# A change to a kernel

A Trainium2 kernel in Tile for eight cores. Each change is traced through the code before it is run; then its result is given, and at the end why.

## The inputs

From the reference program:

~~~python
D_MODEL = 1024
BATCH = 1
SEQ = 1024
DEPTH = 1
D_RG = D_MODEL
RG_BLOCK_W = 256
RG_BLOCKS = D_RG // RG_BLOCK_W
CONV_W = 4
RG_C = 8.0
HG_EXPAND = 128
HG_HEADS = D_MODEL // HG_EXPAND
HG_DK = HG_EXPAND
HG_DV = D_MODEL // HG_HEADS
HG_CHUNK = 32
F_MIN = 1e-30
D_FF = 4 * D_MODEL
NORM_EPS = 1e-6
SPLIT_SIZES = (D_RG, D_RG, HG_HEADS * HG_DK, HG_HEADS * HG_DK, HG_HEADS * HG_DV, HG_HEADS * HG_DV, D_MODEL, D_MODEL)
D_IN = sum(SPLIT_SIZES)
SPLIT_POINTS = tuple(np.cumsum(SPLIT_SIZES)[:-1].tolist())
kernel_name = 'hybrid_rglru_hgrn2_gated_trunk'
_drawn_inputs = setup_float32
def setup_float32(seed: int = 0) -> dict:
    key = jax.random.key(0)
    ks = jax.random.split(key, 20)
    f32 = jnp.float32
    nrm = lambda k, shape, scale: jax.random.normal(k, shape, f32) * scale
    a_c = jax.random.uniform(ks[10], (DEPTH, D_RG), f32, minval=0.9, maxval=0.999)
    a0 = a_c ** (1.0 / RG_C)
    lam = jnp.log(a0) - jnp.log1p(-a0)
    return {
        'x': jax.random.normal(ks[0], (BATCH, SEQ, D_MODEL), f32),
        'lb_logits': nrm(ks[1], (DEPTH, HG_HEADS * HG_DK), 0.1),
        'norm_mix': 1.0 + nrm(ks[2], (DEPTH, D_MODEL), 0.02),
        'w_in': nrm(ks[3], (DEPTH, D_MODEL, D_IN), D_MODEL ** -0.5),
        'conv_w': nrm(ks[4], (DEPTH, CONV_W, D_RG), CONV_W ** -0.5),
        'conv_b': nrm(ks[5], (DEPTH, D_RG), 0.02),
        'w_r': nrm(ks[6], (DEPTH, RG_BLOCKS, RG_BLOCK_W, RG_BLOCK_W), RG_BLOCK_W ** -0.5),
        'b_r': nrm(ks[7], (DEPTH, D_RG), 0.02),
        'w_i': nrm(ks[8], (DEPTH, RG_BLOCKS, RG_BLOCK_W, RG_BLOCK_W), RG_BLOCK_W ** -0.5),
        'b_i': nrm(ks[9], (DEPTH, D_RG), 0.02),
        'lam': lam,
        'hg_norm': 1.0 + nrm(ks[11], (DEPTH, HG_DV), 0.02),
        'w_out': nrm(ks[12], (DEPTH, D_MODEL, D_MODEL), D_MODEL ** -0.5),
        'norm_mlp': 1.0 + nrm(ks[13], (DEPTH, D_MODEL), 0.02),
        'w_up': nrm(ks[14], (DEPTH, D_MODEL, D_FF), D_MODEL ** -0.5),
        'w_down': nrm(ks[15], (DEPTH, D_FF, D_MODEL), D_FF ** -0.5),
        'norm_final': 1.0 + nrm(ks[16], (D_MODEL,), 0.02),
    }
def setup_float32(seed=0):
    import zlib
    import numpy as np
    out = dict(_drawn_inputs(seed))
    spreads = {}
    factors = {'norm_mix': 4.769,
     'b_r': 49.143,
     'b_i': 40.889,
     'hg_norm': 21.941,
     'norm_mlp': 13.672,
     'norm_final': 8.175,
     'conv_b': 4.785}
    for name, (base, spread) in spreads.items():
        noise = np.random.default_rng([zlib.crc32(name.encode()), seed]).standard_normal(out[name].shape)
        drawn = base * np.exp(spread * noise) if base else spread * noise
        out[name] = __import__('jax').numpy.asarray(drawn.astype(out[name].dtype))
    for name, factor in factors.items():
        out[name] = (out[name] * factor).astype(out[name].dtype)
    return out
def setup_inputs():
    return {k: jnp.asarray(v).astype(jnp.bfloat16) for k, v in setup_float32(0).items()}
~~~

## The kernel

This version passes the check below.

~~~python
import contextlib
import numpy as np
import concourse.bass as bass
import concourse.tile as tile
from concourse import mybir
from concourse.kernels.custom_comms import mesh
from concourse.libnrt import PhysicalAddress
from concourse.replica_groups import get_dma_mask_from_physical, logical_to_physical_core_id
BF = mybir.dt.bfloat16
F32 = mybir.dt.float32
U8 = mybir.dt.uint8
ACTF = mybir.ActivationFunctionType
OP = mybir.AluOpType
WDN_ORDER = [0, 1, 4, 3, 2, 6, 5, 7]
GROUPS = [list(range(8))]
CORES = ("core_a", "core_b", "hbm")
PARTS = [(0, 80, [(0, 0, 0, 64), (64, 1, 0, 16)]), (80, 48, [(0, 1, 16, 48)])]
def input_shard_spec():
    return {
        "w_r": (None, ("core_a", "core_b"), None, "hbm"),
        "w_i": (None, ("core_a", "core_b"), None, "hbm"),
        "b_r": (None, CORES),
        "b_i": (None, CORES),
        "lam": (None, CORES),
        "conv_w": (None, None, CORES),
        "conv_b": (None, CORES),
    }
def route(arm, rank):
    dst = logical_to_physical_core_id(arm.logical - arm.logical % 8 + rank, arm.node_id_4)
    pa = PhysicalAddress.from_phys(dst, node_id=arm.node_id_4)
    return pa.pnc, pa.rid, get_dma_mask_from_physical(arm.pa.phys, dst)
def level_masks():
    m = np.zeros((128, 6, 32), np.float32)
    for p in range(128):
        s = p % 32
        for t in range(32):
            if s == t:
                m[p, 0, t] = 1
            for lv in range(5):
                h = 1 << lv
                if s // (2 * h) == t // (2 * h) and s % (2 * h) < h and t % (2 * h) >= h:
                    m[p, 1 + lv, t] = 1
    return m
def kernel(tc: tile.TileContext, ins: dict, outs: list) -> None:
    nc = tc.nc
    pid = nc.partition_id()
    x = ins["x"]
    w_in = ins["w_in"]
    masks_d = nc.inline_tensor(level_masks().reshape(128, 192), name="lvl_masks")
    own = pid * 128
    hb = pid % 2
    w_in_v = w_in[0].rearrange("(k p) n -> p k n", p=128)
    KB = 1024
    with (
        tc.sbuf_pool(name="cst", bufs=1) as cst,
        tc.sbuf_pool(name="tmp", bufs=1) as tmp,
        tc.sbuf_pool(name="sh", bufs=1) as sh,
        tc.sbuf_pool(name="wp", bufs=1) as wp,
        tc.sbuf_pool(name="ov", bufs=1) as ov,
        tc.psum_pool(name="ps", bufs=1) as ps,
    ):
        def mm(name, dt=F32, shape=(128, 512)):
            return ps.tile(list(shape), dt, name=name, tag="mm", bufs=3)
        def sc(name, dt=F32, shape=(128, 512)):
            return ps.tile(list(shape), dt, name=name, tag="sc", bufs=3)
        def tp(name, dt=BF, shape=(128, 512)):
            return ps.tile(list(shape), dt, name=name, tag="tp", bufs=2)
        def rpow(dst, src, nh):
            nc.gpsimd.tensor_scalar(dst, src, 1e-6, None, OP.add)
            nc.gpsimd.tensor_tensor(dst, dst, nh, OP.pow)
        wout = cst.tile([128, 8, 1024], BF, name="wout")
        xoT = cst.tile([128, 8, 2, 64], BF, name="xoT")
        ident = cst.tile([128, 128], BF, name="ident")
        pv = cst.tile([128, 48], F32, name="pv")
        csp = cst.tile([128, 2], F32, name="csp")
        neghalf = cst.tile([128, 4], F32, name="neghalf")
        onesm = cst.tile([128, 128], BF, name="onesm")
        zero = cst.tile([128, 1], F32, name="zero")
        eps = cst.tile([128, 1], F32, name="eps")
        pre = cst.tile([128, 1], F32, name="pre")
        masku = cst.tile([128, 6, 32], U8, name="masku")
        Pz = [cst.tile([128, 4, 128], BF, name=f"Pz{i}") for i in range(2)]
        y2 = [cst.tile([128, 8, 64], BF, name=f"y{i}") for i in range(2)]
        xt03 = ov.tile([128, 4, 1024], BF, name="xt03", offset=0)
        hown = ov.tile([128, 512], BF, name="hown", offset=8 * KB)
        hT0 = ov.tile([128, 8, 512], BF, name="hT0", offset=16 * KB)
        hT1 = ov.tile([128, 8, 512], BF, name="hT1", offset=56 * KB)
        cacc = [ov.tile([128, 512], F32, name=f"cacc{i}", offset=(24 + 2 * i) * KB) for i in range(2)]
        xc = ov.tile([128, 1024], BF, name="xc", offset=28 * KB)
        xcr = ov.tile([128, 1024], BF, name="xcr", offset=30 * KB)
        wts = {}
        o = 32 * KB
        for nm in ("f", "q", "v", "xa", "ga", "ma", "g", "mb"):
            wts[nm] = ov.tile([128, 8, 128], BF, name=f"w_{nm}", offset=o)
            o += 2 * KB
        wr = ov.tile([128, 2, 128], BF, name="wr", offset=50 * KB)
        wi = ov.tile([128, 2, 128], BF, name="wi", offset=50 * KB + 512)
        xo = ov.tile([128, 1024], BF, name="xo", offset=51 * KB)
        rows = ov.tile([48, 128], BF, name="rows", offset=53 * KB)
        rmix = ov.tile([8, 128], BF, name="rmix", offset=53 * KB + 512)
        lam = ov.tile([128, 1], BF, name="lam", offset=53 * KB + 512 + 256)
        warm = ov.tile([128, 512], BF, name="warm", offset=54 * KB)
        maskf = ov.tile([128, 6, 32], F32, name="maskf", offset=55 * KB)
        xs = sh.tile([128, 1027], BF, name="xs", offset=0)
        rg = 2080
        thr = sh.tile([128, 1024], F32, name="thr", offset=rg)
        tau = sh.tile([128, 1024], F32, name="tau", offset=rg + 4 * KB)
        thi = sh.tile([128, 1024], BF, name="thi", offset=rg + 8 * KB)
        hsb = sh.tile([128, 512], BF, name="hsb", offset=rg + 10 * KB)
        ix = sh.tile([128, 1024], BF, name="ix", offset=rg + 12 * KB)
        nc.vector.memset(warm[:], 0.0)
        nc.vector.memset(onesm[:], 1.0 / 1024.0)
        nc.vector.memset(eps[:], 1e-6)
        nc.vector.memset(zero[:], 0.0)
        nc.vector.memset(neghalf[:], -0.5)
        nc.vector.memset(rows[:], 0.0)
        nc.gpsimd.memset(ident[:], 0.0)
        nc.gpsimd.affine_select(ident[:], ident[:], pattern=[[-1, 128]], compare_op=OP.not_equal, fill=1.0,
                                base=0, channel_multiplier=1)
        nc.scalar.activation(pre[:], eps[:], ACTF.Softplus)
        row = lambda ap: ap.rearrange("(r p) -> r p", p=128)
        xts = [xt03[:, i, :] for i in range(4)]
        def ldx(i):
            nc.sync.dma_start(out=xts[i], in_=x[0, i * 128:(i + 1) * 128, :])
        def ldw(nm, seg):
            nc.sync.dma_start(out=wts[nm][:], in_=w_in_v[:, :, bass.ds(own + seg * 1024, 128)])
        after = mybir.DependencyInfo(mybir.DependencyClass.Sync, mybir.DependencyReason.DATA)
        flight = []
        def paced(out, in_, window=2):
            dma = nc.sync.dma_start(out=out, in_=in_)
            if len(flight) >= window:
                tc.add_manual_dep(dma.ins, flight[-window].ins.name, after, reason="few loads outstanding")
            flight.append(dma)
            return dma
        for i in range(4):
            ldx(i)
        nc.scalar.dma_start(out=lam[:], in_=ins["lam"][0].rearrange("(p o) -> p o", o=1))
        nc.scalar.dma_start(out=rmix[:], in_=row(ins["norm_mix"][0]))
        for r, nm in ((1, "b_r"), (2, "b_i"), (3, "hg_norm")):
            nc.gpsimd.dma_start(out=rows[r:r + 1, :], in_=row(ins[nm][0]))
        ldw("f", 3)
        ldw("q", 2)
        for hh in range(2):
            nc.sync.dma_start(out=xo[64 * hh:64 * hh + 64, :], in_=x[0, bass.ds(pid * 64 + hh * 512, 64), :])
        ldw("v", 4)
        ldw("xa", 0)
        paced(wts["ga"][:], w_in_v[:, :, bass.ds(own + 1024, 128)], 3)
        for half, o in ((0, hb * 128), (1, 128 - hb * 128)):
            nc.sync.dma_start(out=wr[:, half, :], in_=ins["w_r"][0, 0, bass.ds(o, 128), :])
            nc.sync.dma_start(out=wi[:, half, :], in_=ins["w_i"][0, 0, bass.ds(o, 128), :])
        wout_v = ins["w_out"][0].rearrange("(k p) n -> p k n", p=128)
        wup_v = ins["w_up"][0].rearrange("(k p) n -> p k n", p=128)
        wups = [wp.tile([128, 8, 512], BF, name=f"wup{i}", offset=8 * KB * i) for i in range(8)]
        for nm, seg in (("ma", 6), ("g", 5)):
            paced(wts[nm][:], w_in_v[:, :, bass.ds(own + seg * 1024, 128)], 3)
        def late_loads(behind):
            dma = paced(wts["mb"][:], w_in_v[:, :, bass.ds(own + 7 * 1024, 128)])
            tc.add_manual_dep(dma.ins, behind.ins.name, after, reason="behind the exchange")
            for i in range(4):
                paced(wout[:, :, i * 256:(i + 1) * 256], wout_v[:, :, i * 256:(i + 1) * 256], 3)
            for i in range(8):
                for j in range(2):
                    c = i * 512 + j * 256
                    paced(wups[i][:, :, j * 256:(j + 1) * 256], wup_v[:, :, c:c + 256])
        b_r, b_i, hgn = pv[:, 1:2], pv[:, 2:3], pv[:, 3:4]
        gmlp = pv[:, 24:32]
        dgf = cst.tile([128, 8, 128], BF, name="dgf")
        def params(lo, hi):
            pr = tp("pr", shape=(128, 48))
            nc.tensor.transpose(pr[:], rows[:], ident[0:48, 0:48])
            nc.vector.tensor_copy(pv[:, lo:hi], pr[:, lo:hi])
        def final_gain():
            for k in range(8):
                d = nc.gpsimd.tensor_scalar(dgf[:, k, :], ident[:], pv[:, 32 + k:33 + k], None, OP.mult)
                tc.add_manual_dep(d.ins, sent[1].ins.name, after, reason="behind the recurrence")
        def st_act(xt, c0=0, c1=1024):
            st = tmp.tile([128, 2], F32, name="st", bufs=8)
            junk = tmp.tile([128, 1024], BF, name="junk", tag="gs")
            nc.scalar.activation(junk[:, c0:c1], xt[:, c0:c1], ACTF.Square, scale=1.0 / 32.0,
                                 accum_out=st[:, 0:1])
            if c1 - c0 == 1024:
                nc.scalar.activation(st[:, 1:2], st[:, 0:1], ACTF.Identity, bias=eps[:])
            return st
        def st_dve(i, c0=0, c1=1024, add=None, between=None):
            st = tmp.tile([128, 2], F32, name="st", bufs=8)
            junk = tmp.tile([128, 1024], BF, name="junk", tag="junk")
            nc.vector.scalar_tensor_tensor(junk[:, c0:c1], xts[i][:, c0:c1], 1.0 / 1024.0, xts[i][:, c0:c1],
                                           OP.mult, OP.mult, accum_out=st[:, 0:1])
            if between:
                between()
            nc.vector.scalar_tensor_tensor(st[:, 1:2], st[:, 0:1], 1e-6, zero[:] if add is None else add[:, 0:1],
                                           OP.add, OP.add)
            return st
        def st_pow(st):
            nc.gpsimd.tensor_tensor(st[:, 1:2], st[:, 1:2], neghalf[:, 0:1], OP.pow)
        def st_diag(st):
            D = tmp.tile([128, 128], BF, name="D", bufs=4)
            nc.vector.tensor_scalar(D[:], ident[:], st[:, 1:2], None, OP.mult)
            return D
        def norm_trans(Ds, k, part):
            pt = (sc if k % 2 else mm)("pt", shape=(128, 256))
            for i in range(2):
                nc.tensor.matmul(pt[:, i * 128:(i + 1) * 128], lhsT=xts[2 * part + i][:, k * 128:(k + 1) * 128],
                                 rhs=Ds[i][:], start=True, stop=True)
            h = hT0[:, k, part * 256:(part + 1) * 256]
            if k % 2 == 1:
                nc.scalar.activation(h, pt[:], ACTF.Copy, scale=gm[:, k:k + 1])
            else:
                nc.vector.tensor_scalar(h, pt[:], gm[:, k:k + 1], None, OP.mult)
        def own_norm(D):
            pt = sc("ph", shape=(128, 8, 64))
            for k in range(8):
                nc.tensor.matmul(pt[:, k, :], lhsT=xo[64:128, k * 128:(k + 1) * 128], rhs=D[64:128, 64:128],
                                 start=True, stop=True)
            return nc.vector.tensor_tensor(hown[:].rearrange("p (k t) -> p k t", k=8), pt[:],
                                           gm[:].unsqueeze(2).to_broadcast([128, 8, 64]), OP.mult)
        def share_norm():
            with tc.collective(replica_groups=GROUPS, shared_outs=[hT1[:]], sems=1, stream="norm") as cc:
                cc.remote_dma_broadcast_einops(hT1[:], hown[:], remote_sem=cc.sems[0], repeat="R p f -> S p R f")
                cc.wait_inc(cc.sems[0], 16, acquire=[hT1[:]], expected_ns=5000)
        def proj_step(p, nm, hh, k):
            if hh:
                out, rhs = p[:].rearrange("p (r t) -> p r t", r=8), hT1[:, :, k * 64:(k + 1) * 64]
            else:
                out, rhs = p[:], hT0[:, k, :]
            nc.tensor.matmul(out, lhsT=wts[nm][:, k, :], rhs=rhs, start=(k == 0), stop=(k == 7))
        def proj(nm, hh):
            p = mm("pj_" + nm)
            for k in range(8):
                proj_step(p, nm, hh, k)
            return p
        state = {"S": None, "Sb": None}
        hg = {}
        def in_f(hh, pf):
            f = tmp.tile([128, 512], F32, name="f", bufs=2)
            K = tmp.tile([128, 512], BF, name="K", bufs=2)
            nc.scalar.activation(f[:], pf[:], ACTF.Sigmoid)
            nc.scalar.activation(K[:], pf[:], ACTF.Sigmoid, scale=-1.0)
            nc.vector.tensor_scalar(f[:], f[:], 1e-30, None, OP.max)
            hg[hh] = dict(f=f, K=K)
        def in_q(hh, first=None):
            pq = proj("q", hh)
            sg = tmp.tile([128, 512], BF, name="sg")
            q = tmp.tile([128, 512], BF, name="q")
            Q = tmp.tile([128, 512], BF, name="Q", bufs=2)
            nc.scalar.activation(sg[:], pq[:], ACTF.Sigmoid)
            res = first() if first else None
            nc.vector.tensor_tensor(q[:], pq[:], sg[:], OP.mult)
            nc.vector.tensor_tensor(Q[:], q[:], hg[hh]["f"][:], OP.mult)
            hg[hh].update(q=q, Q=Q)
            return res
        def in_v(hh):
            pvv = mm("pj_v", shape=(128, 4, 128))
            for c in range(4):
                for k in range(8):
                    if hh:
                        for j in range(2):
                            nc.tensor.matmul(pvv[64 * j:64 * j + 64, c, :],
                                             lhsT=hT1[:, 2 * c + j, k * 64:(k + 1) * 64], rhs=wts["v"][:, k, :],
                                             start=(k == 0), stop=(k == 7))
                    else:
                        nc.tensor.matmul(pvv[:, c, :], lhsT=hT0[:, k, c * 128:(c + 1) * 128], rhs=wts["v"][:, k, :],
                                         start=(k == 0), stop=(k == 7))
            V = tmp.tile([128, 4, 128], BF, name="V", bufs=2)
            nc.scalar.copy(V[:], pvv[:])
            hg[hh]["V"] = V
        def hg_levels(hh):
            f, K, q, Q = (hg[hh][n] for n in ("f", "K", "q", "Q"))
            S1 = sc("S1", shape=(128, 4, 4, 32))
            S2 = sc("S2", shape=(128, 2, 4, 32))
            S3 = sc("S3", shape=(128, 4, 96))
            Pd = tmp.tile([128, 4, 32], BF, name="Pd", bufs=2)
            P = Pz[hh]
            def small(lv, kk, qq):
                S = S1[:, lv] if lv < 4 else S2[:, lv - 4]
                for b in range(16):
                    c, j = b // 4, b % 4
                    nc.tensor.matmul(S[32 * j:32 * j + 32, c, :], lhsT=kk[:, 32 * b:32 * b + 32],
                                     rhs=qq[:, 32 * b:32 * b + 32], start=True, stop=True)
                mf = maskf[:, lv].unsqueeze(1).to_broadcast([128, 4, 32])
                mu = masku[:, lv].unsqueeze(1).to_broadcast([128, 4, 32])
                with tc.high_priority():
                    if lv == 0:
                        nc.vector.tensor_tensor(Pd[:], S, mf, OP.mult)
                    else:
                        nc.vector.copy_predicated(Pd[:], mu, S)
            small(0, K, q)
            yield
            T = f
            nT = 512
            for lv in range(7):
                h = 1 << lv
                if lv < 5:
                    small(1 + lv, K, Q)
                elif lv == 5:
                    for c in range(4):
                        for i in range(2):
                            a = c * 128 + 64 * i
                            nc.tensor.matmul(S3[64 * i:64 * i + 32, c, 64:96], lhsT=K[:, a:a + 32],
                                             rhs=Q[:, a + 32:a + 64], start=True, stop=True)
                else:
                    for c in range(4):
                        a = c * 128
                        nc.tensor.matmul(S3[0:64, c, 0:64], lhsT=K[:, a:a + 64], rhs=Q[:, a + 64:a + 128],
                                         start=True, stop=True)
                nT //= 2
                Tv = T[:].rearrange("p (b two) -> p b two", two=2)
                Qv = Q[:].rearrange("p (b two h) -> p b two h", two=2, h=h)
                Kv = K[:].rearrange("p (b two h) -> p b two h", two=2, h=h)
                with tc.high_priority():
                    nc.vector.tensor_tensor(Qv[:, :, 1, :], Qv[:, :, 1, :],
                                            Tv[:, :, 0].unsqueeze(2).to_broadcast([128, nT, h]), OP.mult)
                hg[hh]["lastK"] = nc.gpsimd.tensor_tensor(Kv[:, :, 0, :], Kv[:, :, 0, :],
                                        Tv[:, :, 1].unsqueeze(2).to_broadcast([128, nT, h]), OP.mult)
                Tn = tmp.tile([128, nT], F32, name=f"T{lv}", bufs=2 if lv == 6 else 1)
                nc.vector.tensor_tensor(Tn[:], Tv[:, :, 0], Tv[:, :, 1], OP.mult)
                T = Tn
                if lv < 6:
                    yield
            for j in range(4):
                nc.gpsimd.tensor_copy(P[32 * j:32 * j + 32, :, 32 * j:32 * j + 32], Pd[32 * j:32 * j + 32])
            nc.scalar.copy(P[0:32, :, 32:64], S3[0:32, :, 64:96])
            nc.scalar.copy(P[64:96, :, 96:128], S3[64:96, :, 64:96])
            nc.scalar.copy(P[0:64, :, 64:128], S3[0:64, :, 0:64])
            hg[hh]["T"] = T
            yield
        def hg_out(hh):
            K, Q, V, T, P = hg[hh]["K"], hg[hh]["Q"], hg[hh]["V"], hg[hh]["T"], Pz[hh]
            pk = tp("pk")
            for c in range(4):
                nc.tensor.transpose(pk[:, c * 128:(c + 1) * 128], K[:, c * 128:(c + 1) * 128], ident[:])
            KT = tmp.tile([128, 4, 128], BF, name="KT")
            nc.scalar.copy(KT[:], pk[:].rearrange("p (c k) -> p c k", c=4))
            yield
            dS = sc("dS", shape=(128, 4, 128))
            for c in range(4):
                nc.tensor.matmul(dS[:, c, :], lhsT=KT[:, c, :], rhs=V[:, c, :], start=True, stop=True)
            Sb = [state["Sb"]]
            for c in range(4):
                if hh == 1 and c == 3:
                    break
                Sn = tmp.tile([128, 128], F32, name="Sn", bufs=3)
                if state["S"] is None:
                    nc.vector.tensor_copy(Sn[:], dS[:, c, :])
                else:
                    nc.vector.scalar_tensor_tensor(Sn[:], state["S"][:], T[:, c:c + 1], dS[:, c, :], OP.mult, OP.add)
                Sbn = tmp.tile([128, 128], BF, name="Sbn", bufs=6)
                nc.vector.tensor_copy(Sbn[:], Sn[:])
                state["S"], state["Sb"] = Sn, Sbn
                Sb.append(Sbn)
            yield
            po = sc("po", shape=(128, 4, 128))
            for c in range(4):
                nc.tensor.matmul(po[:, c, :], lhsT=P[:, c, :], rhs=V[:, c, :], start=True, stop=(Sb[c] is None))
                if Sb[c] is not None:
                    nc.tensor.matmul(po[:, c, :], lhsT=Q[:, c * 128:(c + 1) * 128], rhs=Sb[c][:],
                                     start=False, stop=True)
            ms = tmp.tile([128, 4], F32, name="ms")
            src = po
            if hh == 0:
                src = tmp.tile([128, 8, 128], BF, name="pob", tag="junk")[:, 0:4]
                nc.vector.tensor_copy(src, po[:])
            for c in range(4):
                ojunk = tmp.tile([128, 128], BF, name="ojunk")
                if hh == 0:
                    nc.vector.scalar_tensor_tensor(ojunk[:], src[:, c, :], 1.0 / 128.0, src[:, c, :], OP.mult, OP.mult,
                                                   accum_out=ms[:, c:c + 1])
                else:
                    nc.scalar.activation(ojunk[:], po[:, c, :], ACTF.Square, scale=128.0 ** -0.5,
                                         accum_out=ms[:, c:c + 1])
            rpow(ms[:], ms[:], neghalf[:])
            hg[hh]["o"] = src, ms
            yield
        def rg_conv(hh, pj):
            a0 = cacc[hh]
            t0 = hh * 512
            nc.scalar.activation(a0[:], pj[:], ACTF.Identity, scale=pv[:, 7:8], bias=pv[:, 8:9])
            nc.scalar.copy(xs[:, 3 + t0:515 + t0], pj[:])
            yield
            for j in (2, 1, 0):
                dst = xc[:, t0:t0 + 512] if j == 0 else a0[:]
                nc.vector.scalar_tensor_tensor(dst, xs[:, t0 + j:t0 + j + 512], pv[:, 4 + j:5 + j], a0[:],
                                               OP.mult, OP.add)
            yield
        def rg_swap():
            n = 0
            with tc.collective(replica_groups=GROUPS, shared_outs=[xcr[:]], sems=1, stream="pair") as cc:
                for arm in tc.SwitchCoreId([mybir.EngineType.Pool]):
                    p, rid, mask = route(arm, arm.logical % 8 ^ 1)
                    cc.remote_dma(xcr[:], xc[:], remote_sem=cc.sems[0], pid=p, routing_id=rid, dma_engine_mask=mask)
                    assert n in (0, mask.bit_count())
                    n = mask.bit_count()
                cc.wait_inc(cc.sems[0], n, acquire=[xcr[:]], expected_ns=4000)
        def rg_gates(hh):
            t0 = hh * 512
            for w, b, gt in ((wr, b_r, thr), (wi, b_i, thi)):
                pg = mm("pg")
                nc.tensor.matmul(pg[:], lhsT=w[:, 0, :], rhs=xc[:, t0:t0 + 512], start=True, stop=False)
                nc.tensor.matmul(pg[:], lhsT=w[:, 1, :], rhs=xcr[:, t0:t0 + 512], start=False, stop=True)
                nc.scalar.activation(gt[:, t0:t0 + 512], pg[:], ACTF.Sigmoid, bias=b)
            nc.gpsimd.tensor_tensor(ix[:, t0:t0 + 512], thi[:, t0:t0 + 512], xc[:, t0:t0 + 512], OP.mult)
        def rg_scan():
            nc.scalar.activation(tau[:], thr[:], ACTF.Tanh, scale=csp[:, 0:1])
            with tc.high_priority():
                nc.scalar.activation(thr[:], thr[:], ACTF.Exp, scale=csp[:, 1:2])
                nc.scalar.activation(tau[:], tau[:], ACTF.Sqrt)
            for hh in range(2):
                c = slice(hh * 512, hh * 512 + 512)
                nc.vector.scalar_tensor_tensor(ix[:, c], thr[:, c], 1.0, ix[:, c], OP.add, OP.mult)
            yield
            for hh in range(2):
                c = slice(hh * 512, hh * 512 + 512)
                with tc.high_priority() if hh == 0 else contextlib.nullcontext():
                    d = nc.vector.tensor_tensor(tau[:, c], tau[:, c], ix[:, c], OP.mult)
                    if hh:
                        tc.add_manual_dep(d.ins, sent[0].ins.name, after, reason="behind the first exchange")
                    else:
                        urgent[0] = nc.vector.tensor_tensor_scan(tau[:, c], thr[:, c], tau[:, c], 0.0, OP.mult, OP.add)
                    if hh:
                        nc.vector.tensor_tensor_scan(hsb[:], thr[:, c], tau[:, c], tau[:, 511:512], OP.mult, OP.add)
                yield
        gt = {}
        gm = cst.tile([128, 8], F32, name="gm")
        def g_ga(hh):
            pga = proj("ga", hh)
            gs = tmp.tile([128, 512], F32, name="gs")
            nc.scalar.activation(gs[:], pga[:], ACTF.Square)
            nc.vector.scalar_tensor_tensor(gs[:], gs[:], 1.0 / 0.044715, pga[:], OP.add, OP.mult)
            nc.scalar.activation(gs[:], gs[:], ACTF.Sigmoid, scale=2.0 * 0.7978845608028654 * 0.044715)
            gel = tmp.tile([128, 512], BF, name="gel", bufs=2)
            nc.vector.tensor_tensor(gel[:], pga[:], gs[:], OP.mult)
            gt[hh] = [gel]
        def g_ma(hh):
            pma = tp("pj_ma", F32, shape=(128, 512)) if hh else mm("pj_ma")
            for k in range(8):
                proj_step(pma, "ma", hh, k)
            sma = tmp.tile([128, 512], BF, name="sma")
            nc.scalar.activation(sma[:], pma[:], ACTF.Sigmoid)
            gt[hh].append(sma)
            if hh == 0:
                nc.vector.tensor_tensor(gt[hh][0][:], gt[hh][0][:], sma[:], OP.mult)
        def g_g(hh):
            pgg = proj("g", hh)
            sgg = tmp.tile([128, 512], BF, name="sgg")
            nc.scalar.activation(sgg[:], pgg[:], ACTF.Sigmoid)
            gb = tmp.tile([128, 512], BF, name="gb", bufs=2)
            urgent["gb", hh] = nc.vector.tensor_tensor(gb[:], pgg[:], sgg[:], OP.mult)
            gt[hh].append(gb)
        def g_mb(hh):
            pmb = mm("pj_mb")
            for k in range(8):
                proj_step(pmb, "mb", hh, k)
                if k == 3:
                    yield
            smb = tmp.tile([128, 512], BF, name="smb")
            nc.scalar.activation(smb[:], pmb[:], ACTF.Sigmoid)
            nc.vector.tensor_tensor(gt[hh][2][:], gt[hh][2][:], smb[:], OP.mult)
            yield
        def g_send(hh):
            gel, sma, gb = gt[hh]
            if hh:
                d = nc.gpsimd.tensor_tensor(gel[:], gel[:], sma[:], OP.mult)
                tc.add_manual_dep(d.ins, hg[1]["lastK"].ins.name, after, reason="behind the levels")
            src, ms = hg[hh]["o"]
            on = tmp.tile([128, 4, 128], BF, name="on", bufs=2)
            d = nc.vector.tensor_tensor(on[:], src[:, :, :], ms[:].unsqueeze(2).to_broadcast([128, 4, 128]), OP.mult)
            tc.add_manual_dep(d.ins, urgent[hh].ins.name, after, reason="behind the longer chain")
            ya = tmp.tile([128, 512], BF, name="ya")
            nc.gpsimd.tensor_tensor(ya[:], hsb[:] if hh else tau[:, 0:512], gel[:], OP.mult)
            pon = tp("pon")
            for c in range(4):
                nc.tensor.transpose(pon[:, c * 128:(c + 1) * 128], on[:, c, :], ident[:])
            yT = tmp.tile([128, 8, 64], BF, name="yT")
            yb = tmp.tile([128, 512], BF, name="yb")
            nc.vector.scalar_tensor_tensor(yb[:], pon[:], hgn, gb[:], OP.mult, OP.mult)
            last = nc.vector.tensor_tensor(yT[:].rearrange("p a b -> p (a b)"), yb[:], ya[:], OP.add)
            mesh.tile_mesh_alltoall_device(tc, y2[hh][:], yT[:], "R p S f -> S p R f", replica_groups=GROUPS)
            sent.append(last)
        def own_tokens():
            for g in range(2):
                pt = tp("pxo", shape=(128, 4, 128))
                for k in range(4):
                    nc.tensor.transpose(pt[:, k, :], xo[:, (4 * g + k) * 128:(4 * g + k + 1) * 128], ident[:])
                nc.scalar.copy(xoT[:, 4 * g:4 * g + 4].rearrange("p k a b -> p k (a b)"), pt[:])
        x1 = [sh.tile([128, 8, 64], F32, name=f"x1_{i}", offset=2 * KB * i) for i in range(2)]
        h2 = [sh.tile([128, 8, 64], BF, name=f"h2_{i}", offset=(4 + i) * KB) for i in range(2)]
        hid = sh.tile([128, 32, 128], BF, name="hid", offset=6 * KB)
        sqs = [sh.tile([128, 8, 64], BF, name=f"sq{i}", offset=(16 + i) * KB) for i in range(2)]
        qb = [sh.tile([128, 64], F32, name=f"qb{i}", offset=18 * KB + 256 * i) for i in range(2)]
        qe = [sh.tile([80, 1], F32, name=f"qe{i}", offset=18 * KB + 512 + 32 * i) for i in range(2)]
        got = []
        def out_half(g, half):
            h = slice(4 * half, 4 * half + 4)
            po2 = sc("po2", shape=(128, 4, 64))
            for d in range(4):
                for r in range(8):
                    c = (4 * half + d) * 128
                    m = nc.tensor.matmul(po2[:, d, :], lhsT=wout[:, r, c:c + 128], rhs=y2[g][:, r, :],
                                         start=(r == 0), stop=(r == 7))
                    if half + d + r == 0:
                        got.append(m)
            nc.vector.tensor_tensor(x1[g][:, h], po2[:], xoT[:, h, g, :], OP.add)
            urgent[g + 1] = nc.vector.tensor_tensor(h2[g][:, h], x1[g][:, h], gmlp[:, h].unsqueeze(2).to_broadcast([128, 4, 64]),
                                    OP.mult)
            nc.scalar.activation(sqs[g][:, h], x1[g][:, h], ACTF.Square)
        def up_block(g, b):
            pu = mm("pu", shape=(128, 8, 64))
            for k in range(8):
                for j in range(8):
                    ff = 8 * b + j
                    nc.tensor.matmul(pu[:, j, :], lhsT=wups[ff // 4][:, k, (ff % 4) * 128:(ff % 4 + 1) * 128],
                                     rhs=h2[g][:, k, :], start=(k + j == 0), stop=(k + j == 14))
            rl = sh.tile([128, 8, 64], BF, name=f"rl{b}", offset=(14 + b % 2) * KB)
            nc.scalar.activation(rl[:], pu[:], ACTF.Relu)
            nc.vector.tensor_tensor(hid[:, 8 * b:8 * b + 8, 64 * g:64 * g + 64], rl[:], rl[:], OP.mult)
        def up_stats(g):
            pst = tp("pst", F32, shape=(128, 64))
            for k in range(8):
                nc.tensor.matmul(pst[:], lhsT=onesm[:], rhs=sqs[g][:, k, :], start=(k == 0), stop=(k == 7))
            nc.vector.tensor_scalar(qb[g][:], pst[:], 1e-6, None, OP.add)
            nc.vector.tensor_tensor(x1[g][:], x1[g][:], qb[g][:].unsqueeze(1).to_broadcast([128, 8, 64]), OP.mult)
            if g == 0:
                return
            for part in range(2):
                n, pieces = PARTS[part][1], PARTS[part][2]
                psq = tp("psq", F32, shape=(n, 1))
                for p0, gg, c0, w in pieces:
                    for k in range(8):
                        nc.tensor.matmul(psq[p0:p0 + w], lhsT=sqs[gg][:, k, c0:c0 + w], rhs=onesm[:, 0:1],
                                         start=(k == 0), stop=(k == 7))
                nc.vector.tensor_scalar(qe[part][0:n], psq[:], 1e-6, None, OP.add)
                nc.vector.tensor_scalar(qe[part][0:n], qe[part][0:n], qe[part][0:n], 1e-6, OP.mult, OP.mult)
        sent = []
        urgent = {}
        def start():
            for P in Pz:
                nc.vector.memset(P[:], 0.0)
            nc.vector.memset(xs[:, 0:3], 0.0)
            pw = mm("pw")
            for i in range(13):
                nc.tensor.matmul(pw[:], lhsT=warm[:, 0:128], rhs=warm[:], start=True, stop=True)
            prm = tp("prm", shape=(128, 8))
            nc.tensor.transpose(prm[:], rmix[:], ident[0:8, 0:8])
            for i in range(2):
                nc.tensor.matmul(pw[:], lhsT=warm[:, 0:128], rhs=warm[:], start=True, stop=True)
            nc.scalar.activation(csp[:, 0:1], lam[:], ACTF.Softplus, scale=-1.0)
            nc.scalar.activation(pre[:], eps[:], ACTF.Sigmoid)
            s0 = st_dve(0)
            st_pow(s0)
            s1 = st_dve(1)
            st_pow(s1)
            s2 = st_act(xts[2])
            st_pow(s2)
            Ds = [st_diag(s0)]
            s3a = st_act(xts[3], 0, 512)
            s3 = st_dve(3, 512, 1024, s3a, lambda: Ds.append(st_diag(s1)))
            st_pow(s3)
            nc.vector.tensor_copy(gm[:], prm[:])
            Ds.append(st_diag(s2))
            pf = mm("pj_f")
            for n in range(20):
                if n < 16:
                    norm_trans(Ds[2 * (n // 8):], n % 8, n // 8)
                    if n == 2:
                        Ds.append(st_diag(s3))
                if n >= 4:
                    k, part = (n - 4) % 8, (n - 4) // 8
                    c = slice(part * 256, part * 256 + 256)
                    nc.tensor.matmul(pf[:, c], lhsT=wts["f"][:, k, :], rhs=hT0[:, k, c], start=(n == 4), stop=(n == 19))
            nc.gpsimd.tensor_scalar(csp[:, 0:1], csp[:, 0:1], 0.0, 4.0, OP.max, OP.mult)
            nc.gpsimd.tensor_scalar(csp[:, 1:2], csp[:, 0:1], -2.0, None, OP.mult)
            nc.gpsimd.dma_start(out=maskf[:], in_=masks_d[:, :].rearrange("p (a b) -> p a b", a=6))
            nc.gpsimd.dma_start(out=rows[4:8, :], in_=ins["conv_w"][0])
            nc.gpsimd.dma_start(out=rows[8:9, :], in_=row(ins["conv_b"][0]))
            nc.gpsimd.dma_start(out=rows[24:32, :], in_=row(ins["norm_mlp"][0]))
            nc.gpsimd.dma_start(out=rows[32:40, :], in_=row(ins["norm_final"]))
            in_f(0, pf)
            so = st_act(xo)
            st_pow(so)
            Do = in_q(0, lambda: st_diag(so))
            nc.gpsimd.tensor_copy(masku[:], maskf[:])
            in_v(0)
            return own_norm(Do)
        def mixer():
            L0 = hg_levels(0)
            L1 = hg_levels(1)
            O0 = hg_out(0)
            O1 = hg_out(1)
            next(L0)
            share_norm()
            px = mm("pj_xa")
            for k in range(8):
                proj_step(px, "xa", 0, k)
                if k == 1:
                    next(L0)
            params(0, 48)
            C0 = rg_conv(0, px)
            next(C0)
            next(L0)
            next(C0)
            g_ga(0)
            next(L0)
            own_tokens()
            C1 = rg_conv(1, proj("xa", 1))
            next(C1)
            next(L0)
            next(C1)
            in_f(1, proj("f", 1))
            next(L0)
            rg_swap()
            in_q(1)
            next(L0)
            in_v(1)
            next(L0)
            next(L1)
            g_ma(0)
            next(O0)
            next(L1)
            rg_gates(0)
            rg_gates(1)
            R = rg_scan()
            next(R)
            next(R)
            next(O0)
            next(L1)
            with tc.high_priority():
                g_g(0)
            next(L1)
            next(O0)
            for _ in g_mb(0):
                pass
            next(L1)
            g_ga(1)
            next(L1)
            g_ma(1)
            with tc.high_priority():
                g_send(0)
            next(R)
            next(L1)
            g_g(1)
            next(L1)
            MB = g_mb(1)
            next(MB)
            next(O1)
            next(MB)
            next(O1)
            out_half(0, 0)
            out_half(0, 1)
            next(O1)
            up_block(0, 0)
            up_stats(0)
            up_block(0, 1)
            g_send(1)
            final_gain()
            up_block(0, 2)
            up_block(0, 3)
            out_half(1, 0)
            out_half(1, 1)
            up_block(1, 0)
            up_stats(1)
            for b in range(1, 4):
                up_block(1, b)
        ET = mybir.EngineType
        with tc.manual_schedule(engines={ET.PE, ET.Activation, ET.DVE, ET.Pool}):
            made = start()
        late_loads(made)
        with tc.manual_schedule(engines={ET.PE}):
            mixer()
        wdn_v = ins["w_down"][0].rearrange("(k p) n -> p k n", p=128)
        wdn = {}
        for n, i in enumerate(WDN_ORDER):
            w = ov.tile([128, 4, 1024], BF, name=f"wdn{i}", offset=8 * KB * i)
            for j in range(2):
                dma = paced(w[:, 2 * j:2 * j + 2, :], wdn_v[:, 4 * i + 2 * j:4 * i + 2 * j + 2, :])
                tc.add_manual_dep(dma.ins, got[0 if n < 3 else 1].ins.name, after, reason="behind the exchange")
            wdn[i] = w
        def down(part):
            c0, nt, pieces = PARTS[part]
            base = 32 * KB + part * 8 * KB
            xb = wp.tile([128, 8, nt], BF, name=f"xb_{part}", offset=base)
            sq = wp.tile([128, 8, nt], BF, name=f"sq2_{part}", offset=base + 2 * KB)
            ob = wp.tile([nt, 1024], BF, name=f"ob_{part}", offset=base + 4 * KB)
            r2 = wp.tile([nt, 1], F32, name=f"r2_{part}", offset=base + 6 * KB)
            every = wp.tile([nt, 7, 1024], BF, name=f"every{part}", offset=16 * KB * part)
            order = [4 * i + j for i in WDN_ORDER for j in range(4)]
            pd = [sc(f"pd{i}", shape=(128, 4, nt)) for i in range(2)]
            def dn(half, n):
                ff = order[n]
                for d in range(4):
                    c = (4 * half + d) * 128
                    nc.tensor.matmul(pd[half][:, d, :], lhsT=wdn[ff // 4][:, ff % 4, c:c + 128],
                                     rhs=hid[:, ff, c0:c0 + nt], start=(n == 0 and d == 0),
                                     stop=(n == 31 and d == 3))
            if part == 0:
                for n in range(32):
                    dn(0, n)
                    dn(1, n)
                yield
            ps2 = mm("ps2", F32, shape=(nt, 1))
            ptx = [tp("ptx", F32, shape=(nt, 4, 128)) for _ in range(2)]
            for half in range(2):
                if part == 1:
                    for n in range(8 * half, 32):
                        dn(half, n)
                        if n % 8 == 7:
                            yield
                h = slice(4 * half, 4 * half + 4)
                for p0, g, t0, w in pieces:
                    nc.vector.tensor_tensor(xb[:, h, p0:p0 + w], pd[half][:, :, p0:p0 + w], x1[g][:, h, t0:t0 + w],
                                            OP.add)
                nc.scalar.activation(sq[:, h], xb[:, h], ACTF.Square)
                if part == 0:
                    yield
                elif half == 0:
                    for n in range(8):
                        dn(1, n)
                for k in range(4 * half, 4 * half + 4):
                    nc.tensor.matmul(ptx[half][:, k % 4, :], lhsT=xb[:, k, :], rhs=dgf[:, k, :], start=True, stop=True)
                for k in range(4 * half, 4 * half + 4):
                    nc.tensor.matmul(ps2[:], lhsT=sq[:, k, :], rhs=onesm[:, 0:1], start=(k == 0), stop=(k == 7))
            nc.scalar.activation(r2[:], ps2[:], ACTF.Sqrt, bias=qe[part][0:nt])
            nc.vector.reciprocal(r2[:], r2[:])
            nc.scalar.activation(ob[:, 0:512], ptx[0][:].rearrange("p a b -> p (a b)"), ACTF.Copy, scale=r2[:])
            nc.vector.tensor_scalar(ob[:, 512:1024], ptx[1][:].rearrange("p a b -> p (a b)"), r2[:], None, OP.mult)
            def rows_of(g, t0, w):
                return outs[0][0, g * 512:(g + 1) * 512, :].rearrange("(r p) d -> p r d", p=64)[t0:t0 + w]
            for p0, g, t0, w in pieces:
                (nc.scalar if part else nc.sync).dma_start(out=rows_of(g, t0, w)[:, 0, :], in_=ob[p0:p0 + w, :])
            with tc.collective(replica_groups=GROUPS, shared_outs=[every[:]], sems=1,
                               stream=f"gather{part}") as cc:
                for arm in tc.SwitchCoreId([mybir.EngineType.Pool, mybir.EngineType.SP]):
                    me = arm.logical % 8
                    if me:
                        p, rid, mask = route(arm, 0)
                        cc.remote_dma(every[:, me - 1, :], ob[:], remote_sem=cc.sems[0], pid=p, routing_id=rid,
                                      dma_engine_mask=mask)
                    else:
                        cc.wait_entry_barrier(synchronizes=[every[:]])
                        peers = [logical_to_physical_core_id(arm.logical + r, arm.node_id_4) for r in range(1, 8)]
                        n = sum(get_dma_mask_from_physical(q, arm.pa.phys).bit_count() for q in peers)
                        cc.wait_inc(cc.sems[0], n, acquire=[every[:]])
                        for p0, g, t0, w in pieces:
                            nc.sync.dma_start(out=rows_of(g, t0, w)[:, 1:8, :], in_=every[p0:p0 + w])
        with tc.manual_schedule(engines={ET.PE}):
            nc.scalar.activation(pre[:], qb[1][:, 0:1], ACTF.Sqrt)
            DA = down(0)
            DB = down(1)
            next(DA)
            next(DA)
            next(DB)
            next(DB)
            next(DA)
            next(DB)
            for _ in DA:
                pass
            for _ in DB:
                pass
~~~

## The check

Each version is built for the chip and then run in the instruction-level simulator with its race detector on. The run must end, and the outputs must be finite and agree with the reference within bounds. A version can fail by a data race, a semaphore race, a deadlock, NaN or inf, wrong values, a read of memory that it has not written, or a refusal by the build. The simulator fills memory that was never written with NaN and refuses most reads of bytes that still belong to an earlier tile. Tile gives a tile its slot at its first write; tiles of one tag take their slots in the order in which the code first writes them, while other ready work may be reordered; a deadlock over slots is found when the kernel is built. The race detector takes semaphore waits and drains, with what follows from them, as order. Queue order serves between TensorE's matmuls and transposes, except in the row-tile case below; on another engine it does not order a compute instruction's write after an earlier compute instruction's read, whatever the distance. It also counts as data races, when nothing orders them, two engines on one PSUM bank and 32-partition quadrant, reads included; two matmuls from different row tiles of one tiling mode into one bank and quadrant; and two Pool instructions in which different Q7 cores both read or both write the same 16 partitions, the cores being counted from each operand's start partition. A wait on an engine's compute instruction covers its earlier compute instructions. Most reads of SBUF or PSUM bytes last written under another tensor's name are refused, padding included.

## Change 1, to the kernel above

~~~diff
--- before.py
+++ after.py
@@ -413,9 +413,10 @@
                 with tc.high_priority() if hh == 0 else contextlib.nullcontext():
                     d = nc.vector.tensor_tensor(tau[:, c], tau[:, c], ix[:, c], OP.mult)
                     if hh:
-                        tc.add_manual_dep(d.ins, sent[0].ins.name, after, reason="behind the first exchange")
+                        tc.add_manual_dep(d.ins, urgent[1].ins.name, after, reason="behind the other half")
                     else:
-                        urgent[0] = nc.vector.tensor_tensor_scan(tau[:, c], thr[:, c], tau[:, c], 0.0, OP.mult, OP.add)
+                        d = nc.vector.tensor_tensor_scan(tau[:, c], thr[:, c], tau[:, c], 0.0, OP.mult, OP.add)
+                        tc.add_manual_dep(d.ins, urgent[0].ins.name, after, reason="the shorter chain first")
                     if hh:
                         nc.vector.tensor_tensor_scan(hsb[:], thr[:, c], tau[:, c], tau[:, 511:512], OP.mult, OP.add)
                 yield
@@ -456,15 +457,20 @@
             nc.scalar.activation(smb[:], pmb[:], ACTF.Sigmoid)
             nc.vector.tensor_tensor(gt[hh][2][:], gt[hh][2][:], smb[:], OP.mult)
             yield
+        def g_on(hh):
+            src, ms = hg[hh]["o"]
+            on = tmp.tile([128, 4, 128], BF, name="on", bufs=2)
+            d = nc.vector.tensor_tensor(on[:], src[:, :, :], ms[:].unsqueeze(2).to_broadcast([128, 4, 128]), OP.mult)
+            if hh:
+                tc.add_manual_dep(d.ins, urgent[hh].ins.name, after, reason="behind the longer chain")
+            hg[hh]["on"] = on
+            return d
         def g_send(hh):
             gel, sma, gb = gt[hh]
+            on = hg[hh]["on"]
             if hh:
                 d = nc.gpsimd.tensor_tensor(gel[:], gel[:], sma[:], OP.mult)
                 tc.add_manual_dep(d.ins, hg[1]["lastK"].ins.name, after, reason="behind the levels")
-            src, ms = hg[hh]["o"]
-            on = tmp.tile([128, 4, 128], BF, name="on", bufs=2)
-            d = nc.vector.tensor_tensor(on[:], src[:, :, :], ms[:].unsqueeze(2).to_broadcast([128, 4, 128]), OP.mult)
-            tc.add_manual_dep(d.ins, urgent[hh].ins.name, after, reason="behind the longer chain")
             ya = tmp.tile([128, 512], BF, name="ya")
             nc.gpsimd.tensor_tensor(ya[:], hsb[:] if hh else tau[:, 0:512], gel[:], OP.mult)
             pon = tp("pon")
@@ -620,13 +626,15 @@
             rg_gates(1)
             R = rg_scan()
             next(R)
-            next(R)
             next(O0)
             next(L1)
             with tc.high_priority():
                 g_g(0)
             next(L1)
             next(O0)
+            with tc.high_priority():
+                urgent[0] = g_on(0)
+            next(R)
             for _ in g_mb(0):
                 pass
             next(L1)
@@ -635,7 +643,6 @@
             g_ma(1)
             with tc.high_priority():
                 g_send(0)
-            next(R)
             next(L1)
             g_g(1)
             next(L1)
@@ -647,6 +654,8 @@
             out_half(0, 0)
             out_half(0, 1)
             next(O1)
+            next(R)
+            g_on(1)
             up_block(0, 0)
             up_stats(0)
             up_block(0, 1)
~~~

### Trace

1. The diff, hunk by hunk.
   - `rg_scan`: the manual edge on the second-half multiply moves from `sent[0]` to `urgent[1]`. The first-half scan no longer defines `urgent[0]`; it now takes an edge from it. The buffers are `tau`, `thr`, `ix` and `hsb` in pool `sh`.
   - `g_on` is split out of `g_send`. It writes `on` (pool `tmp`, bufs=2) from `hg[hh]["o"]`, and only `hh == 1` keeps the edge on `urgent[hh]`.
   - `mixer`, first part: the second `next(R)` moves behind the third `next(O0)` and the new `urgent[0] = g_on(0)`.
   - `mixer`, second part: the third `next(R)` leaves its place after `g_send(0)`.
   - `mixer`, third part: the third `next(R)` and `g_on(1)` now follow `out_half(0, 0)`, `out_half(0, 1)` and the third `next(O1)`.

2. Are the names there when they are used? `urgent[0]` is set by `g_on(0)` just before the second `next(R)`, which reads it. `hg[0]["o"]` is set on the third `next(O0)`, and the three calls stand after `g_ma(0)`, after the first `next(R)`, and after `next(L1)` following `g_g(0)`. `urgent[1]` is written by `urgent[g + 1] = nc.vector.tensor_tensor(h2[g][:, h], ...)` with g=0. It is set by half 0, then replaced by half 1, before the third `next(R)`. `hg[1]["o"]` comes from the third `next(O1)`, right before `g_on(1)`. No lookup fails while the code is traced.

3. Does the first half of the chain close? The multiply on `tau[:, 0:512]` and the scan into the same columns are traced at the second `next(R)`. `g_on(0)` needs `pob` and `ms`, and neither needs `tau`. The edge therefore goes from `on` to the scan only. `g_send(0)` then reads `tau[:, 0:512]` in `nc.gpsimd.tensor_tensor(ya[:], hsb[:] if hh else tau[:, 0:512], gel[:], OP.mult)`, traced after the scan, so the data dependency is tracked. This half closes at that line.

4. Are the `tmp` tiles in order? `ms` has one buffer. Its second version is written at the third `next(O1)`, and the first version's last reader is `g_on(0)`, traced long before. `on` has two buffers and two versions. `pob` shares tag `junk` and is read only up to `g_on(0)`. No tag is asked for a slot that a later request holds back.

5. Now the second half of the scan. It is traced after `out_half(0, ...)`, whose outputs live in `sh` at fixed offsets. The byte ranges per partition, with `rg = 2080`, are:
   - `xs`: 0 to 2054.
   - `thr`: 2080 to 6176, 1024 fp32.
   - `tau`: 6176 to 10272.
   - `thi`: 10272 to 12320.
   - `hsb`: 12320 to 13344.
   - `ix`: 14368 to 16416.
   - `x1[0]`: 0 to 2048.
   - `h2[0]`: 4096 to 5120.
   - `sqs[0]`: 16384 to 17408.
   - `hid`: 6144 to 14336.

   `x1[0]` meets only `xs`, whose last reader is the convolution, far earlier. `h2[0]` lies wholly inside `thr`: (4096 - 2080) / 4 = 504 to (5120 - 2080) / 4 = 760. So it covers `thr` columns 504 to 759, of which 512 to 759 belong to the second half. `sqs[0]` covers the last 32 bytes of `ix`, elements 1008 to 1023, also second half.

6. Who still needs those bytes? At the third `next(R)`, `c` is 512 to 1024. The first instruction is `nc.vector.tensor_tensor(tau[:, c], tau[:, c], ix[:, c], OP.mult)`, which reads `ix` 1008 to 1023. The next is `nc.vector.tensor_tensor_scan(hsb[:], thr[:, c], tau[:, c], tau[:, 511:512], ...)`, which reads `thr` 512 to 1023. Both are accessors of tiles whose bytes `out_half(0, ...)` claims.

7. Can `h2[0]` take its bytes before that? A tile gets its place at its first write, and a tile's release depends on all of its accessors, the later-traced ones included. The first write to `h2[0]` is in `out_half(0, 0)`, `h2[0][:, 0:4]`. It needs the release of `thr`, so it must follow the scan into `hsb`.

8. Can that scan run first? It reads `tau[:, c]`, so it follows the second-half multiply. That multiply now carries `tc.add_manual_dep(d.ins, urgent[1].ins.name, after, reason="behind the other half")`. `urgent[1]` at that point is the write `h2[0][:, 4:8]` of `out_half(0, 1)`, which comes after `h2[0]` has its place. The chain in full is:
   - `h2[0]` write waits for the release of `thr`.
   - The release of `thr` waits for the scan into `hsb`.
   - That scan waits for the multiply into `tau[:, 512:1024]`.
   - The multiply waits for `urgent[1]`, a write of `h2[0]`.

   This is a closed cycle with no free choice of order in it. Priority cannot break it, because every link is a data, release or manual edge.

9. Did the replaced edge have the same shape? Before the change the multiply waited for `sent[0]`, the add into `yT` in `g_send(0)`, which touches nothing in the `sh` pool beyond `tau[:, 0:512]` through `ya`. `h2[0]` then waited for the scan, and the scan waited for nothing in `out_half`. The cycle is new with this diff.

10. Is there a second lock besides the manual edge? The square into `sqs[0]` needs `ix` released, and `ix` is last read by the same multiply, which waits for `urgent[1]`. That write depends on `x1[0]` but not on `sqs[0]`, so this link alone would not close. On the PE queue, manual order puts O1's `po` matmuls after those of `out_half(0, 1)`; these wait for y2[0], not for `h2[0]`, so they add nothing beyond the first cycle.

11. Would a data fault come first instead? If `h2[0]` were placed without waiting for the later readers, the scan would read `thr` bytes belonging to `h2[0]`, a refused read. The release rule makes the earlier place wait for all accessors, so the scheduler runs out of ready work first, and that is found while building.

12. Remaining places. `g_send(1)` reads `hsb`, traced after its write, and `final_gain` reads `sent[1]`, appended by `g_send(1)` just before it. `hid` in `up_block(0, 0)` covers `tau`, `thi` and `hsb`; `hsb` is read by `g_send(1)`, traced after `up_block(0, 1)`. As in the code before, that read does not wait for `hid`, so it adds no cycle of its own. PSUM tags keep their order: neither `g_on` nor `rg_scan` allocates there.

13. Weighing. The cycle between the place of `h2[0]` and the second-half multiply holds on every schedule and is met when slots are assigned. A stale read of `thr` is the only rival and would need another release rule. The forecast is a deadlock found at build.

Verdict before the run: it deadlocks (chance of passing: 4 in 100).

### Result

The version deadlocked.

~~~text
concourse.bass_interp.DeadlockException: Deadlock detected!
Tile every0_2470 (needed by I-2867, InstRemoteDMABroadcastHostgenTriggerAnt from kernel.py::738) is waiting for a slot of tag 'offset=0 bytes=14336 bufs=1 align_bytes=32' of pool 'wp' (bufs=1); live tiles on the bytes of that tag's free slots: wup0_195, wup1_196.
Tile every1_2739 (needed by I-3760, InstRemoteDMABroadcastHostgenTriggerAnt from kernel.py::738) is waiting for a slot of tag 'offset=16384 bytes=14336 bufs=1 align_bytes=32' of pool 'wp' (bufs=1); live tiles on the bytes of that tag's free slots: wup2_197, wup3_198.
Tile sq0_212 (needed by I-1683, InstActivation from kernel.py::511) is waiting for a slot of tag 'offset=16384 bytes=1024 bufs=1 align_bytes=32' of pool 'sh' (bufs=1); live tiles on the bytes of that tag's free slots: ix_163.
Tile h2_0_209 (needed by I-1682, InstTensorTensor from kernel.py::509) is waiting for a slot of tag 'offset=4096 bytes=1024 bufs=1 align_bytes=32' of pool 'sh' (bufs=1); live tiles on the bytes of that tag's free slots: thr_159.
If tiles on the same bytes must be live at the same time, give one of them other bytes, for example with offset= or a larger ring window.
Core 0, ins I-1740, InstTensorTensor from kernel.py::414 deadlocked waiting for instruction I-1718, InstTensorTensor from kernel.py::509 to complete in instruction I-1740
Core 0, ins I-1741, InstTensorScalarPtr from kernel.py::421 deadlocked waiting for instruction I-1740, InstTensorTensor from kernel.py::414 to complete in instruction I-1741
Core 0, ins I-1743, InstTensorTensor from kernel.py::463 deadlocked waiting for instruction I-1718, InstTensorTensor from kernel.py::509 to complete in instruction I-1743
Core 0, ins I-1745, InstMatmult from kernel.py::517 deadlocked waiting for instruction I-1682, InstTensorTensor from kernel.py::509 to complete in instruction I-1745
[cut]
~~~

## Trying a fix

Step 8 found it: h2_0_209 (I-1682) waits for thr_159; its scan I-1741 waits for multiply I-1740, which waits through the new urgent[1] edge for I-1718, a write of h2[0]. The first write needs bytes outside the scan's tiles; sqs[1], written later, can trade places.

~~~diff
--- before.py
+++ after.py
@@ -490,7 +490,7 @@
                 nc.scalar.copy(xoT[:, 4 * g:4 * g + 4].rearrange("p k a b -> p k (a b)"), pt[:])
         x1 = [sh.tile([128, 8, 64], F32, name=f"x1_{i}", offset=2 * KB * i) for i in range(2)]
-        h2 = [sh.tile([128, 8, 64], BF, name=f"h2_{i}", offset=(4 + i) * KB) for i in range(2)]
+        h2 = [sh.tile([128, 8, 64], BF, name=f"h2_{i}", offset=(17 - 12 * i) * KB) for i in range(2)]
         hid = sh.tile([128, 32, 128], BF, name="hid", offset=6 * KB)
-        sqs = [sh.tile([128, 8, 64], BF, name=f"sq{i}", offset=(16 + i) * KB) for i in range(2)]
+        sqs = [sh.tile([128, 8, 64], BF, name=f"sq{i}", offset=(16 - 12 * i) * KB) for i in range(2)]
         qb = [sh.tile([128, 64], F32, name=f"qb{i}", offset=18 * KB + 256 * i) for i in range(2)]
         qe = [sh.tile([80, 1], F32, name=f"qe{i}", offset=18 * KB + 512 + 32 * i) for i in range(2)]
~~~

h2[0] at 17408 to 18432 meets no scan tile, so urgent[1] needs only x1[0] and its inputs. The multiply and scan can then finish and free ix for sqs[0] and thr for sqs[1] at 4096, written only in out_half(1, 0). The pool keeps its size and h2[1] its bytes. The risk is a further lock or race that the deadlock hid, through hid or rl; the traced dependencies show none. Chance of passing: 87 in 100.

The patched version passed the check.

The run confirms that the deadlock is gone and that none of the checked faults lay behind it; the patched version was not run on a chip. The patch cures the fault and keeps all of the change. Neither changed line was tested alone. "written only in `out_half(1, 0)`" is false: `out_half(1, 1)` writes `sqs[1]` too. `sqs[0]` still lies on `ix`, so its first square waits for the delayed multiply.

## Why change 1 failed

Of tiles placed by offset that overlap, Tile keeps the first writes in program order, each waiting for the last use of the earlier tiles on its bytes, so a later-traced reader counts. A manual edge gives no way round that. In the passing kernel the second-half multiply waited for `sent[0]`, which needs no write of `out_half`, so the scan could always finish and free `thr`.

On a chip. The build stops while the instructions are being ordered, so no program exists and nothing reaches a chip.

The trace in hindsight. The forecast of the trace was right, and steps 7 and 8 decided it. Step 2 puts the third `next(O1)` right before `g_on(1)`; the third `next(R)` stands between them, which does not alter the forecast. Step 10's doubt about a second lock is settled in its favour: in the patched version `sqs[0]` still takes bytes of `ix`, with the edge on `urgent[1]` in place, and the check passes. Step 11's rival, a stale read of `thr`, did not occur; the place waited for the live tile.

To carry over. When a manual edge makes an instruction wait for another, check whether that other, or anything it waits for, needs a tile that takes its bytes from an earlier tile which the delayed instruction or its successors still use; if so, the edge and the slot release form a cycle.
